# A change to a kernel

A Trainium2 kernel in raw Bass. Each change is traced through the code before it is run; then its result is given, and at the end why.

## The inputs

From the reference program:

~~~python
D_MODEL = 1024
BATCH = 1
SEQ = 512
DEPTH = 1
F32 = jnp.float32
CHUNK = 64
N_BRANCH = 4
BRANCH_WIDTH = D_MODEL
EPS = 1e-6
SSM_HEAD_DIM = 64
SSM_HEADS = BRANCH_WIDTH // SSM_HEAD_DIM
SSM_GROUPS = 4
SSM_STATE = 128
SSM_CONV = 4
SSM_XBC = BRANCH_WIDTH + 2 * SSM_GROUPS * SSM_STATE
LRU_BLOCKS = 16
LRU_BLOCK = BRANCH_WIDTH // LRU_BLOCKS
LRU_CONV = 4
LRU_C = 8.0
RET_HEADS = 8
RET_QK_DIM = 64
RET_V_DIM = BRANCH_WIDTH // RET_HEADS
RET_QK = RET_HEADS * RET_QK_DIM
ROPE_BASE = 10000.0
RWKV_HEAD = 64
RWKV_HEADS = BRANCH_WIDTH // RWKV_HEAD
RWKV_W_LORA = 64
RWKV_A_LORA = 64
RWKV_G_LORA = 128
RWKV_IN = 3 * BRANCH_WIDTH + RWKV_W_LORA + RWKV_A_LORA + RWKV_G_LORA
RWKV_LN_EPS = 64e-5
D_FF = 256 * ((8 * D_MODEL // 3 + 255) // 256)
FFN_CONV = 3
IN_SPLITS = (BRANCH_WIDTH, SSM_XBC, SSM_HEADS,
             BRANCH_WIDTH, BRANCH_WIDTH,
             RET_QK, RET_QK, BRANCH_WIDTH, BRANCH_WIDTH,
             RWKV_IN,
             N_BRANCH * D_MODEL)
def setup_inputs(seed=0):
    out = dict(first_inputs(seed))
    for name, value in second_inputs(seed + 1).items():
        if name != "x":
            out[name + "_2"] = value
    return out
def setup_inputs(seed=0):
    import zlib
    import numpy as np
    out = dict(_drawn_inputs(seed))
    spreads = {}
    factors = {'c_2': 8.0,
     'ctx_2': 8.0,
     'c_ctx_2': 8.0,
     'w_mod_2': 8.0,
     'b_mod_2': 8.0,
     'norm_mix_2': 8.0,
     'norm_ffn_2': 8.0,
     'w_in_2': 8.0,
     'conv_qkv_2': 8.0,
     'a_log_2': 8.0,
     'dt_bias_2': 8.0,
     'gdn_norm_2': 8.0,
     'na_rpb_2': 8.0,
     'w_out_2': 8.0,
     'w_router_2': 8.0,
     'w_gate_2': 8.0,
     'w_up_2': 8.0,
     'w_down_2': 8.0}
    for name, (base, spread) in spreads.items():
        noise = np.random.default_rng([zlib.crc32(name.encode()), seed]).standard_normal(out[name].shape)
        drawn = base * np.exp(spread * noise) if base else spread * noise
        out[name] = __import__('jax').numpy.asarray(drawn.astype(out[name].dtype))
    for name, factor in factors.items():
        out[name] = (out[name] * factor).astype(out[name].dtype)
    return out
~~~

## The kernel

This version passes the check below. Parts that the changes do not touch are left out, as marked.

~~~python
from contextlib import ExitStack
import numpy as np
import concourse.bass as bass
from concourse import mybir
F32 = mybir.dt.float32
ALU = mybir.AluOpType
ACT = mybir.ActivationFunctionType
AX = mybir.AxisListType
P = 128
D = 1024
KT = D // P
T = 512
TT = T // P
HT = T // 2
EPS = 1e-6
CHUNK = 64
FF = 2816
FT = FF // P
CTX = 256
PLANES = 90
H_PL = 0
MRG_PL = 8
RING_PL = 16
RING = 6
WORK = RING_PL + 2 * RING
# ... lines 26 to 90 left out
    both = lambda m: np.concatenate([m[:64, :64], m[:64, :64]], axis=0).astype(np.float32)
# ... lines 92 to 113 left out
class Chain:
    def __init__(self, sem):
        self.sem, self.n = sem, 0
    def __call__(self, eng, ins):
        self.n += 1
        ins.then_inc(self.sem, 1)
        eng.wait_ge(self.sem, self.n)
class Core:
    def __init__(self, nc, ctx, dram):
# ... lines 123 to 129 left out
        self.ps = ctx.enter_context(nc.psum_tensor("ps", [P, 8, 512], F32))
        self.loaded = [self.sem(f"loaded{i}") for i in range(RING)]
        self.piece_done = self.sem("piece_done")
        self.pieces = 0
        self.ahead = 0
        self.plan, self.planned = [], 0
        self.act_evac = self.sem("act_evac")
        self.dve_evac = self.sem("dve_evac")
# ... lines 138 to 140 left out
        self.st_mul, self.st_cop, self.st_sumd, self.st_sump, self.st_asm, self.st_t = (
            self.sem(f"halves_{x}") for x in ("product", "copied", "sum_dve", "sum_pool", "assembled", "turned"))
        self.n_mul = self.n_cop = self.n_sumd = self.n_sump = self.n_asm = self.n_t = 0
        self.dve_chain = Chain(self.sem("dve_chain"))
        self.act_chain = Chain(self.sem("act_chain"))
        self.pool_chain = Chain(self.sem("pool_chain"))
        self.rms = [self.sem(f"rms_{s}") for s in ("squared", "summed", "inverse", "root", "ready")]
# ... lines 148 to 150 left out
    def sb(self, name, n):
        return self.ctx.enter_context(self.nc.sbuf_tensor(name, [P, n], F32))
    def sem(self, name):
        s = (self.phases or self.ctx).enter_context(self.nc.semaphore(name))
        if self.phases:
            self.used.append(s)
        return s
# ... lines 158 to 165 left out
    def pl(self, i, n=1):
        return self.arena[:, i * T:(i + n) * T]
    def col(self, name, i=0, n=1):
        a = COL_AT[name] + i
        return self.params[:, a:a + n]
    def const(self, name, n=None):
        a = CONST_AT[name]
        return self.cst[:, a:a + (n or dict(CONSTS)[name])]
    def bank(self, b):
        return self.ps[:, b, :]
def load_phase(k, moves, done=None):
    done = done or k.sem(f"moved{k.nc.next_id()}")
    with k.nc.Block() as block:
        @block.sync
        def _(sp):
            for dst, src in moves:
                sp.dma_start(dst, src).then_inc(done, 16)
            sp.wait_ge(done, 16 * len(moves))
def plan(k, step, *args, ring=False, **more):
# ... lines 185 to 197 stand in the diff
                    break
                if later is experts_phase:
                    following = [expert_source(k, *piece) for piece in expert_order()[:RING]]
                    break
            more = dict(more, following=following)
        step(*args, **more)
    k.plan.clear()
def load_following(k, sp, following):
    for i, src in enumerate(following):
        g = k.pieces_end + i
        if g >= RING:
            sp.wait_ge(k.piece_done, g - RING + 1)
        sp.dma_start(k.pl(RING_PL + 2 * (g % RING), 2)[:, :src.shape[-1]], src).then_inc(k.loaded[g % RING], 16)
class Fill:
    def __init__(self, k, fills, banks, tag):
        self.k, self.fills, self.banks = k, fills, banks
        self.piece0, self.ahead = k.pieces, k.ahead
        self.out = k.sem(f"{tag}_fill_out")
        self.step = 0
        k.pieces_end = k.pieces = self.piece0 + len(fills)
    def sync(self, sp, following):
        k = self.k
        for i, (src, _, _) in enumerate(self.fills):
# ... lines 221 to 223 left out
            if g >= RING:
                sp.wait_ge(k.piece_done, g - RING + 1)
            sp.dma_start(k.pl(RING_PL + 2 * (g % RING), 2), src).then_inc(k.loaded[g % RING], 16)
        load_following(k, sp, following)
    def products(self, pe, count):
        k = self.k
        for _ in range(min(count, KT * len(self.fills) - self.step)):
            i, q = divmod(self.step, KT)
            g = self.piece0 + i
            if q == 0:
                pe.wait_ge(k.loaded[g % RING], 16 * (g // RING + 1))
# ... lines 235 to 239 left out
            if q == KT - 1:
                ins.then_inc(k.piece_done, 1)
            self.step += 1
    def evict(self, act, i, func):
        k = self.k
        act.wait_ge(k.piece_done, self.piece0 + i + 1)
        k.nc.scalar.activation(self.fills[i][2], k.bank(self.banks[i % len(self.banks)]), func).then_inc(self.out, 1)
def job(pieces, rhs, eng, dst, m=P, n=T, **more):
    return dict(pieces=pieces, rhs=rhs, eng=eng, dst=dst, m=m, n=n, **more)
def wtile(w, i, kt=KT):
    return [(w[i, :, a * P:min(a + 8, kt) * P], a, min(8, kt - a)) for a in range(0, kt, 8)]
def project_phase(k, jobs, following=(), beside=None, moves=(), ahead=None, side=None, halves=None, afterwards=None, tail=None):
# ... lines 252 to 254 left out
    piece0, a0, d0, c0, q0 = k.pieces, k.n_act, k.n_dve, k.n_conv, k.n_post
    last_piece, evac, na, nd, nconv, npost, np_ = [], [], 0, 0, 0, 0, 0
# ... lines 257 to 276 left out
    pieces = [p for j in jobs for p in j["pieces"]]
    k.pieces_end = piece0 + np_
# ... lines 279 to 284 left out
    def slot(g):
        return k.pl(RING_PL + 2 * (g % RING), 2)
    with nc.Block() as block:
# ... lines 288 to 351 left out
        def _(act):
            if ahead is not None:
                ahead.act(act)
            for i, j in enumerate(jobs):
                if j.get("raw") is not None:
                    nc.scalar.activation(j["raw"], j["raw"], ACT.Sigmoid).then_inc(k.post_done, 1)
                if j["eng"] == "A":
# ... lines 359 to 369 left out
                    if j.get("signal"):
                        act.wait_ge(k.act_evac, evac[i][1])
# ... lines 372 to 378 left out
                elif tail is not None:
                    act.wait_ge(*evac[i])
# ... lines 381 to 384 left out
        def _(dve):
            link = lambda ins: k.dve_chain(dve, ins)
            def take(i, j):
                dve.wait_ge(k.piece_done, last_piece[i])
                src, dst, n = k.bank(i % BANKS)[0:j["m"], 0:j["n"]], j["dst"], j["n"]
                if j.get("taps"):
# ... lines 391 to 399 left out
                    ins.then_inc(k.dve_evac, 1)
                    if j.get("post"):
                        dve.wait_ge(k.dve_evac, evac[i][1])
                        nc.vector.engine_nop().then_inc(k.conv_done, 1)
                    if j.get("mul") is not None:
                        dve.wait_ge(k.dve_evac, evac[i][1])
                        dve.wait_ge(k.post_done, j["needs_n"])
                        link(nc.vector.tensor_tensor(j["mul"], j["mul"], dst, ALU.mult))
                elif j.get("gate") is not None:
                    if j.get("needs_n"):
                        dve.wait_ge(k.post_done, j["needs_n"])
                    if j["first"]:
                        nc.vector.tensor_tensor(dst, src, j["gate"], ALU.mult).then_inc(k.dve_evac, 1)
                    else:
                        nc.vector.tensor_tensor(j["gate"], src, j["gate"], ALU.mult).then_inc(k.dve_evac, 1)
                        dve.wait_ge(k.dve_evac, evac[i][1])
                        link(nc.vector.tensor_tensor(dst, dst, j["gate"], ALU.add))
                elif j.get("times") is not None:
                    nc.vector.tensor_tensor(dst, src, j["times"], ALU.mult).then_inc(k.dve_evac, 1)
                elif j.get("scale") is not None:
                    nc.vector.scalar_tensor_tensor(out=dst, in0=src, scalar=j["scale"], in1=j["add"], op0=ALU.mult,
                                                   op1=ALU.add).then_inc(k.dve_evac, 1)
                else:
                    nc.vector.tensor_tensor(dst, src, j["add"], ALU.add).then_inc(k.dve_evac, 1)
            if ahead is not None:
                ahead.dve(dve)
            for i, j in enumerate(jobs):
                if j["eng"] == "D":
                    take(i, j)
                if side is not None:
                    side.dve(dve, i)
    k.pieces += np_
    k.ahead = len(following)
    k.n_act += na
# ... lines 434 to 439 stand in the diff
        self.sums = sums
        self.c1, self.c7 = (k.pl(copies[0])[:, n * HT:(n + 1) * HT] for n in range(2))
    def x(self, s, i, n):
        v = self.k.pl(s["x"], KT).rearrange("p (q t) -> p q t", t=T)
        return v[:, 4 * i:4 * i + 4, n * HT:(n + 1) * HT]
    def t(self, s, n):
        return self.k.pl(s["t"][n] if isinstance(s["t"], tuple) else s["t"] + 2 * n, 2).rearrange("p (q t) -> p q t", t=HT)
    def sum_plane(self, s, n):
        return self.k.pl(self.sums[(4 * s + n) % len(self.sums)])
def fast_phase(k, jobs, h, following=(), beside=None, moves=(), ahead=None, afterwards=None, tail=None, side=None):
    nc = k.nc
    piece0 = k.pieces
    pieces = [j["pieces"][0] for j in jobs]
    assert all(len(j["pieces"]) == 1 for j in jobs)
    np_ = len(pieces)
    k.pieces_end = piece0 + np_
# ... lines 456 to 459 left out
    a0, d0, q0 = k.n_act, k.n_dve, k.n_post
# ... lines 461 to 480 left out
    for u in h.units:
        if u[0] == "S":
            _, i, n = u
            at = [free.pop(0) for _ in range(4)]
# ... lines 485 to 488 left out
        else:
            _, i = u
            at = free.pop(0)
# ... lines 492 to 494 left out
    product = lambda u, n: (k.st_mul, mul0 + 5 * u["s"] + 1 + ("P1", "P5", "P7", "P6", "P2").index(n))
    closing = lambda u, n: (k.piece_done, piece0 + u["i"] + 1 + ("P3", "P4").index(n))
    copied = lambda u: (k.st_cop, cop0 + u["s"] + 1)
    put_together = lambda u, n: (k.st_asm, asm0 + 5 * u["s"] + 1 + ("Q", "U3", "C22", "C12", "C21").index(n))
    turned = lambda u, n: (k.st_t, t0 + 4 * u["set"] + 1 + ("T1", "T3", "T2", "T4").index(n))
    def summed(u, n):
# ... lines 501 to 505 left out
    def slot(g):
        return k.pl(RING_PL + 2 * (g % RING), 2)
    def part(u, m, i):
        return slot(piece0 + u["i"] + m)[:, i * T:(i + 1) * T]
    def weights_in(eng, u, m):
        g = piece0 + u["i"] + m
        eng.wait_ge(k.loaded[g % RING], 16 * (g // RING + 1))
    plane = lambda u, n: h.sum_plane(u["s"], ("S1", "S3", "S2", "S4").index(n))
# ... lines 514 to 516 left out
        before = splits[u["s"] - 1] if u["s"] else None
# ... lines 518 to 534 left out
            vec.tensor_tensor(plane(u, n), plane(u, "S1"), part(u, 0, 0), ALU.subtract).then_inc(sem, 1)
# ... lines 536 to 540 left out
            vec.tensor_tensor(plane(u, n), part(u, 0, 1), plane(u, "S2"), ALU.subtract).then_inc(sem, 1)
    with nc.Block() as block:
# ... lines 543 to 565 left out
        def _(pool):
            if beside is not None:
                beside(pool)
            if h.pool:
                for n in ("S1", "S3"):
                    sum_op(pool, nc.gpsimd, splits[0], n, k.st_sump)
                for u in splits[1:]:
                    sum_op(pool, nc.gpsimd, u, "S1", k.st_sump)
                    sum_op(pool, nc.gpsimd, u, "S3", k.st_sump)
            if afterwards is not None:
                afterwards(pool)
        @block.tensor
        def _(pe):
            def halved(u, n, lhs, rhs, first=True):
                b = u["banks"][n][0]
                for q in range(4):
                    last = nc.tensor.matmul(k.bank(b)[:, 0:HT], lhs[:, q * P:(q + 1) * P], rhs[:, q, :], start=(first and q == 0), stop=(q == 3),
                                            skip_group_check=True)
# ... lines 584 to 708 left out
        def _(dve):
            link = lambda ins: k.dve_chain(dve, ins)
            started = set()
            def turn(n, only=None):
# ... lines 713 to 735 left out
            def finish(u, m):
# ... lines 737 to 771 left out
                elif j.get("scale") is not None:
                    nc.vector.scalar_tensor_tensor(out=dst, in0=src, scalar=j["scale"], in1=j["add"], op0=ALU.mult,
                                                   op1=ALU.add).then_inc(k.dve_evac, 1)
                else:
                    nc.vector.tensor_tensor(dst, src, j["add"], ALU.add).then_inc(k.dve_evac, 1)
# ... lines 777 to 788 left out
            for ui, u in enumerate(units):
                later = None
                for v in units[ui + 1:ui + (4 if u["kind"] == "S" else 2)]:
                    if v["kind"] == "S" and v["s"] not in summed_units:
                        later = v
# ... lines 794 to 811 left out
                dve.wait_ge(*product(u, "P6"))
                dve.wait_ge(*copied(u))
                nc.vector.tensor_tensor(h.c1, bank("P6"), h.c1, ALU.add).then_inc(k.st_asm, 1)
                dve.wait_ge(*put_together(u, "Q"))
                nc.vector.tensor_tensor(h.c7, bank("P7"), h.c1, ALU.add).then_inc(k.st_asm, 1)
                dve.wait_ge(*put_together(u, "U3"))
                nc.vector.tensor_tensor(raw(u, 1)[:, HT:T], bank("P5"), h.c7, ALU.add).then_inc(k.st_asm, 1)
# ... lines 819 to 822 left out
                dve.wait_ge(*closing(u, "P3"))
                nc.vector.tensor_tensor(raw(u, 0)[:, HT:T], bank("P3"), h.c1, ALU.add).then_inc(k.st_asm, 1)
                if later:
                    sums_late(later)
                finish(u, 0)
                dve.wait_ge(*closing(u, "P4"))
                nc.vector.tensor_tensor(raw(u, 1)[:, 0:HT], bank("P4"), h.c1, ALU.add).then_inc(k.st_asm, 1)
                finish(u, 1)
    k.pieces += np_
    k.ahead = len(following)
    k.n_act += na
    k.n_dve += nd
    k.n_post += npost
    k.n_mul += 5 * ns
    k.n_cop += ns
    k.n_sumd += (2 if h.pool else 4) * ns
    k.n_sump += 2 * ns if h.pool else 0
# ... lines 840 to 851 stand in the diff
        if self.shift is not None:
            self.scaled = self.k.sem(f"norm_scaled{self.base}")
    def sync(self, sp):
        pass
    def sync_later(self, sp):
        pass
    def ready_at(self, c):
        return self.ready, self.base * KT + c + 1
    def act(self, act):
        nc = self.k.nc
        for c in range(0 if self.early else KT):
            self.square(act, c)
        act.wait_ge(self.inverse, self.base + 1)
        nc.scalar.activation(self.rt, self.inv, ACT.Sqrt).then_inc(self.root, 1)
        if self.shift is not None:
            for c in range(KT):
                act.wait_ge(self.scaled, c + 1)
                nc.scalar.activation(self.dst(c), self.dst(c), ACT.Identity, bias=self.shift(c)).then_inc(self.ready, 1)
    def square(self, act, c):
        self.src_in(act, c)
        self.k.nc.scalar.activation(self.sq(c), self.src(c), ACT.Square).then_inc(self.squared, 1)
    def add(self, pe, c):
        pe.wait_ge(self.squared, self.base * KT + c + 1)
        ins = self.k.nc.tensor.matmul(self.sums, self.k.const("ones"), self.sq(c), start=(c == 0), stop=(c == KT - 1), skip_group_check=True)
        if c == KT - 1:
            ins.then_inc(self.summed, 1)
# ... lines 878 to 882 left out
    def dve(self, dve):
        nc = self.k.nc
        link = lambda ins: self.k.dve_chain(dve, ins)
        dve.wait_ge(self.summed, self.base + 1)
# ... lines 887 to 889 left out
        for c in range(KT):
            self.src_in(dve, c)
            ins = nc.vector.scalar_tensor_tensor(out=self.dst(c), in0=self.src(c), scalar=self.weight(c), in1=self.rt, op0=ALU.mult, op1=ALU.mult)
            ins.then_inc(self.ready if self.shift is None else self.scaled, 1)
class HeadNorm:
    def __init__(self, k, planes, gates, weight, scratch):
        self.k, self.planes, self.gates, self.weight = k, planes, gates, weight
        self.sq = lambda c: k.pl(scratch + c)
        self.rows = k.pl(scratch + 4)[0:4, :]
    def begin(self):
        self.squared, self.summed, self.inverse, self.root, self.spread, self.used, self.ready = (
            self.k.sem(f"ln_{x}") for x in ("squared", "summed", "inverse", "root", "spread", "used", "ready"))
# ... lines 902 to 907 left out
    def act(self, act):
        nc = self.k.nc
        for c in range(4):
            nc.scalar.activation(self.sq(c), self.planes[c], ACT.Square).then_inc(self.squared, 1)
# ... lines 912 to 975 left out
class TwoNorms:
    def __init__(self, k, last, first, acc, weights):
        self.k, self.last, self.first, self.acc, self.weights = k, last, first, acc, weights
        first.src_in = lambda eng, c: eng.wait_ge(*last.ready_at(c))
        self.ready_at = first.ready_at
# ... lines 981 to 1000 left out
        for step in self.weights:
# ... lines 1002 to 1005 left out
        ins = k.nc.tensor.matmul(out[:, n:n + 1], k.pl(acc, 16)[:, i * P:(i + 1) * P], k.const("ones")[:, 0:1], start=True, stop=True)
# ... lines 1007 to 1011 left out
    link = lambda ins: k.dve_chain(dve, ins)
# ... lines 1013 to 1025 left out
    link(nc.vector.scalar_tensor_tensor(out=x, in0=y, scalar=2.0, in1=x, op0=ALU.mult, op1=ALU.add))
# ... lines 1027 to 1031 left out
def mamba_phase(k, z, xs, bt, ct, w, fills=(), following=()):
# ... lines 1033 to 1058 left out
    with nc.Block() as block:
        @block.sync
        def _(sp):
            fill.sync(sp, following)
# ... lines 1063 to 1099 left out
        def _(pe):
# ... lines 1101 to 1109 left out
            for n in range(8):
                i, part = n // 2, n % 2
# ... lines 1112 to 1160 left out
        def _(pool):
            for c in range(8):
                pool.wait_ge(y_out, c + 1)
                k.pool_chain(pool, nc.gpsimd.tensor_tensor(k.pl(y0 + c), k.pl(y0 + c), k.pl(z + c), ALU.mult))
        @block.vector
        def _(dve):
# ... lines 1167 to 1185 left out
            for n in range(8):
                i, part = n // 2, n % 2
# ... lines 1188 to 1207 left out
    k.ahead = len(following)
    return y0
def lru_phase(k, gate, xc, r, i, th, fills=(), following=()):
    nc = k.nc
    pl = k.pl
# ... lines 1213 to 1219 left out
        def _(sp):
            fill.sync(sp, following)
        @block.tensor
        def _(pe):
            fill.products(pe, KT * len(fills))
        @block.gpsimd
        def _(pool):
            for c in range(8):
                nc.gpsimd.tensor_tensor(pl(i + c), pl(i + c), pl(xc + c), ALU.mult).then_inc(x_ok, 1)
            for c in range(8):
                pool.wait_ge(h_ok, c + 1)
                k.pool_chain(pool, nc.gpsimd.tensor_tensor(pl(gate + c), pl(gate + c), pl(xc + c), ALU.mult))
# ... lines 1232 to 1260 left out
    k.ahead = len(following)
def head_norm_steps(k, block, y, sq, rows, heads, eps, tag, finish, start=0):
    nc = k.nc
    pl = k.pl
# ... lines 1265 to 1270 left out
    def _(pe):
# ... lines 1272 to 1275 left out
        for c in range(8):
            pe.wait_ge(sqd, c + 1)
            lhs = two_[:, 14 - 2 * c:30 - 2 * c] if two else one[:, 7 - c:15 - c]
# ... lines 1279 to 1281 left out
        for c in range(8):
            if c >= 2:
                pe.wait_ge(used, c - 1)
            lhs = k.const("pairsel")[0:16, c * P:(c + 1) * P] if two else k.const("sel")[0:8, c * P:(c + 1) * P]
            nc.tensor.matmul(k.bank(c % 2), lhs, v, start=True, stop=True).then_inc(spread, 1)
    @block.scalar
    def _(act):
        for c in range(8):
            act.wait_ge(cen, c + 1)
            nc.scalar.activation(pl(sq + c), pl(y + c), ACT.Square).then_inc(sqd, 1)
        act.wait_ge(inv, 1)
        nc.scalar.activation(v, v, ACT.Sqrt).then_inc(root, 1)
    @block.vector
    def _(dve):
        link = lambda ins: k.dve_chain(dve, ins)
# ... lines 1297 to 1308 left out
def ret_phase(k, q, kk, v, g, y, cos, sin, table, w):
    nc = k.nc
    pl = k.pl
# ... lines 1312 to 1316 left out
    tmp = pl(w + 5)
    planes = [q + c for c in range(4)] + [kk + c for c in range(4)]
# ... lines 1319 to 1363 left out
        def _(act):
            for h in range(8):
                act.wait_ge(y_ok, h + 1)
                nc.scalar.activation(pl(y + h), k.bank(6 + h % 2), ACT.Copy).then_inc(y_out, 1)
    def finish(dve, link, c):
        link(nc.vector.scalar_tensor_tensor(out=pl(y + c), in0=pl(y + c), scalar=k.col("ret_norm", c), in1=pl(g + c), op0=ALU.mult, op1=ALU.mult))
    with nc.Block() as block:
        head_norm_steps(k, block, y, v, pl(w + 6), 8, EPS, "rn", finish)
def rwkv_lora_phase(k, kk, sg, a, lora, weights, norm, w):
    nc = k.nc
    pl = k.pl
    sq = lambda c: pl(w + c)
    squared, summed, rooted, made, used = (k.sem(f"v_{s}") for s in ("squared", "summed", "rooted", "made", "used"))
# ... lines 1377 to 1380 left out
        def _(pe):
            for c in range(8):
                pe.wait_ge(squared, c + 1)
                ins = nc.tensor.matmul(k.bank(6)[0:16, :], pair[:, 14 - 2 * c:30 - 2 * c], sq(c), start=(c == 0), stop=(c == 7))
            ins.then_inc(summed, 1)
            for n in range(16):
                if n >= 6:
                    pe.wait_ge(used, n - 5)
                nc.tensor.matmul(k.bank(n % 6), pl(weights + 2 * (n % 2), 2)[:, (n // 2) * P:(n // 2 + 1) * P], pl(lora), start=True, stop=True).then_inc(made, 1)
        @block.scalar
        def _(act):
            for c in range(8):
                nc.scalar.activation(sq(c), pl(kk + c), ACT.Square, scale=k.col("rwkv_k_k", c)).then_inc(squared, 1)
            act.wait_ge(summed, 1)
            nc.scalar.activation(rows, k.bank(6)[0:16, :], ACT.Sqrt).then_inc(rooted, 1)
            for n in range(16):
                act.wait_ge(made, n + 1)
                dst, bias = (pl(sg + n // 2), "rwkv_w0") if n % 2 == 0 else (pl(a + n // 2), "rwkv_a0")
                nc.scalar.activation(dst, k.bank(n % 6), ACT.Sigmoid, bias=k.col(bias, n // 2)).then_inc(used, 1)
        @block.vector
        def _(dve):
            dve.wait_ge(rooted, 1)
            k.dve_chain(dve, nc.vector.tensor_scalar(rows, rows, 1e-12, None, ALU.max))
            k.dve_chain(dve, nc.vector.reciprocal(rows, rows))
def rwkv_core_phase(k, r, kk, v, sg, a, norm, hs, w, last=()):
    nc = k.nc
    pl = k.pl
    at_plane = [w + n for n in range(16)] + [MRG_PL + n for n in range(8)] + [RING_PL + n for n in range(12)]
    own = lambda n: pl(at_plane[n])
    LT, LM, X, XT, Y = (lambda p, n=n: own(5 * (p % 2) + n) for n in range(5))
# ... lines 1411 to 1415 left out
    S = lambda n: ST[:, (n % 4) * P:(n % 4 + 1) * P]
    HS = pl(hs)[:, 0:P]
    cell = lambda h, i: slice(256 * h + 64 * i, 256 * h + 64 * i + 64)
    half = lambda q: slice(64 * q, 64 * q + 64)
# ... lines 1420 to 1430 left out
    before = lambda p: k.small[:, EC - 1 + 8 * p:EC + 7 + 8 * p].rearrange("p (i q) -> p i q", q=2)
# ... lines 1432 to 1444 left out
    cen_ok, sq_ok, inv_ok, root_ok, norm_ok, turned, weighed, rk_ok, bonus_in, bonus_ok, added = (
# ... lines 1446 to 1458 left out
    slot = lambda n: pl(a + 2 * n if n < 4 else sg + 2 * (n - 4), 2)
# ... lines 1460 to 1473 left out
    with nc.Block() as block:
        @block.sync
        def _(sp):
            sp.wait_ge(b_made, PAIRS * len(B))
            for n, (src, _) in enumerate(last):
                sp.dma_start(slot(n), src).then_inc(gate_in[n], 16)
        @block.tensor
        def _(pe):
            def products(l, r, b):
                for i in range(TT):
                    for h, q in ((0, 0), (1, 1), (1, 0), (0, 1)):
                        t = chunk(i, q)
                        ins = nc.tensor.matmul(k.bank(b + h)[half(q), 64 * i:64 * i + 64], l[half(h), t], r[half(h), t], start=True, stop=True)
                return ins
# ... lines 1488 to 1500 left out
            def turn(src, b, by):
                for i in range(TT):
                    t = slice(i * P, (i + 1) * P)
                    if by is None:
                        ins = nc.tensor.transpose(k.bank(b)[:, t], src[:, t], k.const("ident"))
                    else:
                        ins = nc.tensor.matmul(k.bank(b)[:, t], src[:, t], by, start=True, stop=True)
                return ins
# ... lines 1509 to 1906 left out
        def _(dve):
            for step in steps:
                k.dve_chain(dve, step())
def attention_phase(k, q, kt, v, kc, vc, y, w, w2, acc, ffn_weight):
    nc = k.nc
    pl = k.pl
# ... lines 1913 to 1931 left out
        def _(sp):
            for m, (h, i) in enumerate(heads):
                if m >= 4:
                    sp.wait_ge(s_used, m - 3)
                for r in range(2):
                    row = 2 * i + r
                    sp.dma_start(B(m)[64 * r:64 * r + 64, :], k.dram["rpb"][h, :, (7 - row) * 64:(15 - row) * 64]).then_inc(b_in[m % 4], 16)
# ... lines 1939 to 1950 left out
            def turn(m):
                pe.wait_ge(p_ok, m + 1)
                if m >= 1:
                    pe.wait_ge(two_out, m)
                if m >= 2:
                    pe.wait_ge(four_out, m - 1)
                for j in range(6):
                    dst = two[:, j * P:(j + 1) * P] if j < 2 else four(m)[:, (j - 2) * P:(j - 1) * P]
                    ins = nc.tensor.transpose(dst, Sx(m)[:, j * P:(j + 1) * P], k.const("ident"))
                ins.then_inc(t_ok, 1)
# ... lines 1961 to 2017 left out
        def _(pool):
            for m in range(2 * UNITS):
                pool.wait_ge(r_ok, m + 1)
                nc.gpsimd.tensor_scalar(Sx(m), Sx(m), total(m), None, ALU.mult).then_inc(p_ok, 1)
# ... lines 2022 to 2045 left out
    def __init__(self, k, ab, cp, sp0):
        self.k, self.ab, self.sp0 = k, ab, sp0
        self.col = k.pl(cp)
        self.g, self.beta, self.cum = (self.arr(c) for c in (C_G, C_BETA, C_GC))
        self.s = [k.pl(sp0)[:, 48 * n:48 * n + 48] for n in range(3)]
        self.na, self.back = k.pl(sp0)[:, 144:152], k.pl(sp0)[:, 160:208]
        self.rows, self.sums16 = k.pl(sp0 + 1)[0:48, 0:256], k.pl(sp0 + 1)[0:48, 256:272]
        self.ends = k.pl(sp0 + 2)
        self.in_ok, self.sig, self.e_ready, self.e_done, self.g_ok = (k.sem(f"c_{x}") for x in ("in_ok", "sig", "e_ready", "e_done", "g_ok"))
        self.rows_in, self.rows_ok, self.cols_ok, self.back_ok, self.flip_ok = (
            k.sem(f"c_{x}") for x in ("rows_in", "rows_ok", "cols_ok", "back_ok", "flip_ok"))
        self.gc_ok, self.end_in, self.end_ok, self.exps = (k.sem(f"c_{x}") for x in ("gc_ok", "end_in", "end_ok", "exps"))
# ... lines 2058 to 2098 left out
        link = lambda ins: k.dve_chain(dve, ins)
# ... lines 2100 to 2117 left out
        before = sums16.rearrange("p (q b) -> p q b", b=4)[:, :, 0:3].unsqueeze(3).broadcast_to([48, 4, 3, 16])
# ... lines 2119 to 2128 left out
        for half in range(2):
# ... lines 2130 to 2139 left out
    def __init__(self, k, hc, weight, shift, qk, ck, ab, cp, at):
        self.k, self.hc, self.weight, self.shift, self.qk, self.ck, self.ab = k, hc, weight, shift, qk, ck, ab
        pl = k.pl
        self.sq = lambda c: pl(at["sq"] + c % 4)
        self.ctx_sq = lambda c: pl(at["ctx_sq"], 4)[:, c * CTX:(c + 1) * CTX]
        self.inv, self.rt = (pl(at["ctx_inv"])[:, n * CTX:(n + 1) * CTX] for n in range(2))
        self.q_rows, self.k_rows = pl(at["q_rows"])[0:8, :], pl(at["k_rows"])[0:4, 0:CTX]
        self.turn, self.cos, self.sin = pl(at["turn"]), pl(at["cos"]), pl(at["sin"])
        self.at_columns = ab, cp, at["columns"]
    def begin(self, jobs, moved, count):
        k = self.k
        self.jobs, self.moved, self.moves = jobs, moved, count
        self.columns = GdnColumns(k, *self.at_columns)
        sem = lambda name: k.sem(f"side_{name}")
        self.c_squared, self.c_summed, self.c_inverse, self.c_root, self.c_ready = (sem(f"c_{x}") for x in ("squared", "summed", "inverse", "root", "ready"))
        self.q_squared, self.q_summed, self.q_inverse, self.q_root = (sem(f"q_{x}") for x in ("squared", "summed", "inverse", "root"))
        self.q_turned, self.q_turn_used, self.q_spread, self.q_used = (sem(f"q_{x}") for x in ("turned", "turn_used", "spread", "used"))
# ... lines 2157 to 2239 left out
        link = lambda ins: k.dve_chain(dve, ins)
# ... lines 2241 to 2276 left out
def gdn_phase(k, q, kv, ctx_kv, cp, y, planes, late, fills):
    nc = k.nc
    pl = k.pl
# ... lines 2280 to 2283 left out
    at = iter(planes)
    take = lambda n: [pl(next(at)) for _ in range(n)]
    A_SET = [take(5) for _ in range(2)]
    LT, LM, X, XT, Y = (lambda g, n=n: A_SET[g % 2][n] for n in range(5))
# ... lines 2288 to 2290 left out
    S = lambda n, d: S_[2 * (n % 2) + d]
# ... lines 2292 to 2312 left out
    after = lambda g: k.const(("strictTC", "strictC")[direction(g)])
# ... lines 2314 to 2342 left out
    banks_of, users, turn, last_user = {}, {}, 0, {}
    for step in ORDER:
# ... lines 2345 to 2350 left out
    m_made, m_act, m_dve = (k.sem(f"g_m_{x}") for x in ("made", "act", "dve"))
    a_made, a_act, a_dve = (k.sem(f"g_a_{x}") for x in ("made", "act", "dve"))
# ... lines 2353 to 2376 left out
        def _(sp):
            sp.wait_ge(xv_ok, 2 * 4 + 2)
            sp.wait_ge(lm_ok, 5 * 4 + 5)
            sp.wait_ge(*out_at("QK", 5))
            for n, (src, _, _) in enumerate(fills):
                sp.dma_start(fill_planes[n], src).then_inc(fill_in, 16)
# ... lines 2383 to 2790 left out
        def _(sp):
            loads(sp)
# ... lines 2793 to 2815 left out
        def _(act):
            act.wait_ge(sub_ok, 1)
            nc.scalar.activation(lg, lg, ACT.Exp).then_inc(e_ok, 1)
            for n in range(8):
                act.wait_ge(h_ok, n + 1)
                nc.scalar.activation(htv[:, n // 2, (n % 2) * 512:(n % 2) * 512 + 512], k.bank(4 + n % 4), ACT.Copy).then_inc(h_out, 1)
# ... lines 2822 to 2857 left out
def experts_phase(k, lg, slot_t, ht, sel, xe, hid, hid_t, ye, gt, x, scale, late, norm, out, following=()):
    nc = k.nc
    pl = k.pl
# ... lines 2861 to 2863 left out
    SLOTS = EARLY + len(late)
    late_in = [k.sem(f"e_late_in{i}") for i in range(len(late))]
    def slot(g):
        n = (g - base) % SLOTS
        if n < RING:
            return k.pl(RING_PL + 2 * ((base + n) % RING), 2)
        return k.pl(k.spare[n - RING] if n < EARLY else late[n - EARLY], 2)
    def loaded(g):
        n, turn = (g - base) % SLOTS, (g - base) // SLOTS
# ... lines 2873 to 2879 left out
    k.pieces_end = base + len(order)
    H = lambda p: pl(hid + 2 * (p % 2), 2)
    HT = lambda p: pl(hid_t + 2 * (p % 2), 2)
    Y = lambda u: pl(ye + 2 * (u % 3), 2)
# ... lines 2884 to 2891 left out
    with nc.Block() as block:
# ... lines 2893 to 2906 left out
        def _(pe):
# ... lines 2908 to 2927 left out
            def turn(u):
                pe.wait_ge(hid_ok, u + 1)
                if u >= 1:
                    pe.wait_ge(sc_out, 8 * min(u, PAIRS - 2))
                    pe.wait_ge(t_out, u)
                for f in range(8):
                    ins = nc.tensor.transpose(k.bank(4 + f // 4)[:, (f % 4) * P:(f % 4 + 1) * P], H(u)[:, f * P:(f + 1) * P], k.const("ident"))
                ins.then_inc(t_ok, 1)
# ... lines 2936 to 3004 left out
        def _(act):
# ... lines 3006 to 3013 left out
            def turned(u):
# ... lines 3015 to 3072 left out
    k.ahead = 0
def mod_products(k, acc, parts, slots):
# ... lines 3075 to 3102 left out
def order(k, dr, out, stage):
    if True:
        nc = k.nc
        pl = k.pl
        H = lambda c: pl(H_PL + c)
        start = FirstNorm(k, lambda c: pl(MRG_PL + c), H, lambda c: k.col("norm_mix", c), WORK + 44 - KT)
        def dump(first, n=8):
# ... lines 3110 to 3112 left out
        def convs(first, n, dst, wname, bname, taps, post=None, c0=0, nch=None):
# ... lines 3114 to 3122 left out
        def paired(n, first=0, lead=0, s=0):
# ... lines 3124 to 3126 left out
        def merge_filled(y, m, planes, raw, halves, moves=(), ahead=None):
            js = []
            for c in range(KT):
                g = pl(planes[c])
                js.append(job(wtile(dr["w_branch"], 8 * m + c), lambda q: pl(y + q), "D", pl(MRG_PL + c), gate=g,
                              first=(m == 0), raw=g if raw else None))
            plan(k, project_phase, k, js, moves=moves, ahead=ahead, halves=halves)
        def merge(y, m, halves, gates=WORK, moves=()):
            js = []
            for c in range(0, KT, 2):
                for i in (c, c + 1):
                    js.append(job(wtile(dr["w_in"], W_GATE + 8 * m + i), H, "A", pl(gates + i), func=ACT.Sigmoid, signal=True))
                for i in (c, c + 1):
                    js.append(job(wtile(dr["w_branch"], 8 * m + i), lambda q: pl(y + q), "D", pl(MRG_PL + i), gate=pl(gates + i),
                                  first=(m == 0), needs=len(js) - 2))
# ... lines 3142 to 3146 left out
        plan(k, project_phase, k, js, beside=rest_of_consts(k), ahead=start,
             halves=halved(paired(24, lead=2) + [("C", 24)], [H_PL], [WORK + 46], [WORK + 54 + n for n in range(8)] + [WORK + 24]))
        gates = [w + 22 + n for n in range(5)] + [bt, ct, bt + 1]
        plan(k, mamba_phase, k, z, xs, bt, ct, w, fills=gate_fills(0, gates))
# ... lines 3151 to 3167 left out
        plan(k, lru_phase, k, g, xc, r, i, th, fills=gate_fills(1, range(WORK + 44, WORK + 52)))
# ... lines 3169 to 3178 left out
        plan(k, project_phase, k, js, halves=halved(paired(8) + [("C", 8 + i) for i in range(8)] + paired(8, 16), [H_PL], [WORK + 8],
                                                    [WORK + 44 + n for n in range(9)]))
# ... lines 3181 to 3192 left out
        plan(k, project_phase, k, js, moves=[(dr["spill"][c], pl(MRG_PL + c)) for c in range(8)]
             + [(pl(w, 2), dr["lora_w"]), (pl(w + 2, 2), dr["lora_a"])],
             halves=halved(paired(26), [H_PL], [WORK + 24], [WORK + 32 + n for n in range(7)] + [WORK + 47, WORK + 48]))
        plan(k, rwkv_lora_phase, k, kk, sg, aa, lora, w, rows, w + 4)
        plan(k, rwkv_core_phase, k, rr, kk, vv, sg, aa, rows, lora, w, ring=True,
             last=[f[:2] for f in gate_fills(3, [0] * 8)[:5]])
# ... lines 3199 to 3203 left out
        X = WORK
# ... lines 3205 to 3210 left out
        plan(k, project_phase, k, js, halves=halved(paired(4) + [("C", 4 + i) for i in range(3)] + paired(4, 7), [WORK + 8], [WORK + 32],
                                                    [WORK + 40 + n for n in range(9)]), moves=[(pl(X + c), dr["x"][c * P:(c + 1) * P, :]) for c in range(KT)])
        plan(k, k.retire)
        ffn_norm = NormThenSilu(k, lambda c: pl(X + c), H, lambda c: k.col("norm_ffn", c), WORK + 8, early=True)
        plan(k, project_phase, k, [job(wtile(dr["w_out"], c), lambda q: pl(MRG_PL + q), "D", pl(X + c), add=pl(X + c)) for c in range(KT)],
             halves=halved(paired(8), [MRG_PL], [WORK + 16], [WORK + 24 + n for n in range(9)]), afterwards=k.clear_retired, tail=ffn_norm)
        plan(k, k.reuse_retired)
        if stage == "mixed":
            return dump(X)
        hid, tmp, acc = WORK + 18, WORK + 40, WORK + 41
        js = []
        t = lambda c: [(k.col("ffn_conv_w", (2 - s) * 44 + c), s) for s in range(3)]
        for c in range(0, FT, 2):
            for i in (c, c + 1):
                js.append(job(wtile(dr["ffn_up"], FT + i), H, "D", pl(hid + i), taps=t(FT + i),
                              bias=k.col("ffn_conv_b", FT + i), post=silu))
            for i in (c, c + 1):
                js.append(job(wtile(dr["ffn_up"], i), H, "D", pl(tmp), taps=t(i), bias=k.col("ffn_conv_b", i),
                              mul=pl(hid + i), needs=len(js) - 2))
# ... lines 3230 to 3238 stand in the diff
    H = lambda c: pl(H_PL + c)
    mod = lambda part, c, who=0: k.mods[:, 2 * (8 * part + c) + who:2 * (8 * part + c) + who + 1]
    mods = lambda part, who: k.mods[:, 16 * part + who:16 * part + 16:2]
    SH1, SC1, GT1, SH2, SC2, GT2 = range(6)
    wl, wc, wf = (k.mods[:, 96 + 8 * n:104 + 8 * n] for n in range(3))
    mul = lambda o, part, who, name: (lambda: nc.vector.scalar_tensor_tensor(out=o, in0=mods(part, who), scalar=1.0,
                                                                             in1=k.col(name, 0, 8), op0=ALU.add, op1=ALU.mult))
    two = TwoNorms(k, last_norm,
                   Norm(k, lambda c: pl(X + c), H, lambda c: wl[:, c:c + 1], WORK + 18, shift=lambda c: mod(SH1, c)),
                   acc, [mul(wl, SC1, 0, "norm_mix_2"), mul(wc, SC1, 1, "norm_mix_2")])
    Hc = lambda c: pl(MRG_PL, 4)[:, c * CTX:(c + 1) * CTX]
    GQ, GATE, NQ, NKK, NV = WORK + 8, WORK + 20, WORK + 24, WORK + 28, WORK + 32
    CK, NKC, NVC, Y, w = WORK + 36, WORK + 40, WORK + 42, WORK + 44, WORK + 52
    ab = k.small[:, 128:128 + 96].rearrange("p (t m) -> p t m", m=16)
    half = lambda base, c: pl(base + c // 2)[:, (c % 2) * CTX:(c % 2 + 1) * CTX]
    vt = pl(NV, 4).rearrange("p (t c) -> p t c", c=T)
# ... lines 3255 to 3269 left out
    plan(k, project_phase, k, js, ahead=two, side=side,
         halves=Halves(k, [("C", i) for i in range(22)] + [("S", i, 0) for i in range(22, 34, 2)] + [("C", i) for i in range(34, len(js))],
                       [dict(x=H_PL, t=(NV, NV + 2, w + 1, w + 3))], [w + 9, Y, NKC, MRG_PL + 4, MRG_PL + 5], [w + 7]),
         moves=[(Hc(c), dr["ctx"][c * P:(c + 1) * P, :]) for c in range(KT)] + [(pl(cos), dr["cos2"]), (pl(sin), dr["sin2"])])
# ... lines 3274 to 3291 left out
    ht, ye, sel, xe, gt, hid = WORK + 16, WORK + 8, WORK + 14, WORK + 24, WORK + 28, WORK + 32
# ... lines 3293 to 3301 left out
def layout(a):
# ... lines 3303 to 3339 left out
    first = np.clip(q - 8, 0, 48)
# ... lines 3341 to 3380 left out
~~~

## The check

Each version is built for the chip and then run in the instruction-level simulator with its race detector on. The run must end, and the outputs must be finite and agree with the reference within bounds. A version can fail by a data race, a semaphore race, a deadlock, NaN or inf, wrong values, a read of memory that it has not written, or a refusal by the build. The simulator fills memory that was never written with NaN and refuses most reads of bytes that still belong to an earlier tile.

## Change 1, to the kernel above

~~~diff
--- before.py
+++ after.py
@@ -185,13 +185,16 @@
     k.plan.append((step, args, more, ring))
 def run_plan(k):
     for n, (step, args, more, _) in enumerate(k.plan):
-        if step is project_phase or step is experts_phase or "fills" in more:
+        if step is project_phase or step is down_phase or step is experts_phase or "fills" in more:
             following = []
             for later, a, extra, ring in k.plan[n + 1:]:
                 if ring:
                     break
                 if later is project_phase:
                     following = [p[0] for j in a[1] for p in j["pieces"]][:RING]
+                    break
+                if later is down_phase:
+                    following = down_pieces(a[1])[:RING]
                     break
                 if "fills" in extra:
                     following = [f[0] for f in extra["fills"]][:RING]
@@ -434,6 +437,190 @@
     k.n_dve += nd
     k.n_conv += nconv
     k.n_post += npost
+def down_pieces(jobs):
+    return [jobs[c + m]["pieces"][p][0] for c in range(0, len(jobs), 2) for p in range(len(jobs[0]["pieces"])) for m in range(2)]
+def down_phase(k, jobs, planes, turned, sums, copies, following=(), beside=None, tail=None):
+    nc = k.nc
+    piece0, d0 = k.pieces, k.n_dve
+    counts = [p[2] // 2 for p in jobs[0]["pieces"]]
+    first = [p[1] for p in jobs[0]["pieces"]]
+    NP = len(counts)
+    PAIRS_ = len(jobs) // 2
+    STEPS = PAIRS_ * NP
+    pieces = down_pieces(jobs)
+    k.pieces_end = piece0 + len(pieces)
+    made, summed, turn_ok, copied, mixed = (k.sem(f"down_{x}") for x in ("made", "summed", "turned", "copied", "mixed"))
+    c1, c7 = (k.pl(copies)[:, n * HT:(n + 1) * HT] for n in range(2))
+    PRODUCTS = ("P1", "P2", "P5", "P7", "P6", "P3", "P4")
+    FREES = {"P3": 1, "P4": 2}
+    SUMS = ("S1", "S3", "S2", "S4")
+    TURNS = ("T3", "T1", "T2", "T4")
+    def product(s, n):
+        if n in FREES:
+            return k.piece_done, piece0 + 2 * s + FREES[n]
+        return made, 5 * s + PRODUCTS.index(n) + 1
+    def sum_in(s, n):
+        return summed, 4 * s + SUMS.index(n) + 1
+    def turn_in(p, n):
+        return turn_ok, 4 * p + TURNS.index(n) + 1
+    def slot(g):
+        return k.pl(RING_PL + 2 * (g % RING), 2)
+    def weights_in(eng, s, m):
+        g = piece0 + 2 * s + m
+        eng.wait_ge(k.loaded[g % RING], 16 * (g // RING + 1))
+    def part(s, m, i):
+        n = counts[s % NP] * P
+        return slot(piece0 + 2 * s + m)[:, i * n:(i + 1) * n]
+    def plane(s, n):
+        at = (4 * s + SUMS.index(n)) % len(sums)
+        return k.pl(sums[at])[:, 0:counts[s % NP] * P]
+    def x(p, i, n):
+        v = k.pl(planes + first[p] + counts[p] * i, counts[p]).rearrange("p (q t) -> p q t", t=T)
+        return v[:, :, n * HT:(n + 1) * HT]
+    def t(p, n):
+        if n == "T1":
+            return x(p, 0, 1)
+        return k.pl(turned[n][p], 2)[:, 0:counts[p] * HT].rearrange("p (q t) -> p q t", t=HT)
+    def half(u, n):
+        h = 7 * (u % 2) + PRODUCTS.index(n)
+        return k.bank(h // 2)[:, (h % 2) * HT:(h % 2 + 1) * HT]
+    def opens(u, n):
+        h = 7 * (u % 2) + PRODUCTS.index(n)
+        return h % 2 == 0 or PRODUCTS.index(n) == 0
+    evac = lambda c: (k.dve_evac, d0 + c + 1)
+    USED_BY = {"S1": "P5", "S3": "P7", "S2": "P6", "S4": "P3"}
+    with nc.Block() as block:
+        @block.sync
+        def _(sp):
+            for i, src in enumerate(pieces):
+                g = piece0 + i
+                if i < k.ahead:
+                    continue
+                if g >= RING:
+                    sp.wait_ge(k.piece_done, g - RING + 1)
+                sp.dma_start(slot(g)[:, :src.shape[-1]], src).then_inc(k.loaded[g % RING], 16)
+            load_following(k, sp, following)
+        if beside is not None:
+            block.gpsimd(beside)
+        @block.tensor
+        def _(pe):
+            def products(s, n, lhs, rhs):
+                u, p = divmod(s, NP)
+                for q in range(counts[p]):
+                    ins = nc.tensor.matmul(half(u, n), lhs[:, q * P:(q + 1) * P], rhs[:, q, :], start=(p == 0 and q == 0 and opens(u, n)),
+                                           stop=(p == NP - 1 and q == counts[p] - 1), skip_group_check=True)
+                ins.then_inc(k.piece_done if n in FREES else made, 1)
+            for s in range(STEPS):
+                u, p = divmod(s, NP)
+                if p == 0 and u >= 2:
+                    pe.wait_ge(*evac(2 * u - 3))
+                weights_in(pe, s, 0)
+                products(s, "P1", part(s, 0, 0), x(p, 0, 0))
+                products(s, "P2", part(s, 0, 1), x(p, 1, 0))
+                pe.wait_ge(*sum_in(s, "S1"))
+                pe.wait_ge(*turn_in(p, "T1"))
+                products(s, "P5", plane(s, "S1"), t(p, "T1"))
+                pe.wait_ge(*sum_in(s, "S3"))
+                products(s, "P7", plane(s, "S3"), t(p, "T3"))
+                pe.wait_ge(*sum_in(s, "S2"))
+                pe.wait_ge(*turn_in(p, "T2"))
+                products(s, "P6", plane(s, "S2"), t(p, "T2"))
+                pe.wait_ge(*sum_in(s, "S4"))
+                products(s, "P3", plane(s, "S4"), x(p, 1, 1))
+                pe.wait_ge(*turn_in(p, "T4"))
+                weights_in(pe, s, 1)
+                products(s, "P4", part(s, 1, 1), t(p, "T4"))
+                if tail is not None and u >= 1 and p == 0:
+                    tail.add(pe, 2 * u - 2)
+                    tail.add(pe, 2 * u - 1)
+            if tail is not None:
+                tail.add(pe, 2 * PAIRS_ - 2)
+                tail.add(pe, 2 * PAIRS_ - 1)
+        @block.scalar
+        def _(act):
+            for u in range(PAIRS_):
+                act.wait_ge(*product(NP * u + NP - 1, "P1"))
+                if u >= 1:
+                    act.wait_ge(*evac(2 * u - 1))
+                nc.scalar.activation(c1, half(u, "P1"), ACT.Copy).then_inc(copied, 1)
+                if tail is not None:
+                    for c in (2 * u, 2 * u + 1):
+                        act.wait_ge(*evac(c))
+                        tail.square(act, c)
+        @block.vector
+        def _(dve):
+            link = lambda ins: k.dve_chain(dve, ins)
+            add = lambda o, a, b: nc.vector.tensor_tensor(o, a, b, ALU.add)
+            take = lambda o, a, b: nc.vector.tensor_tensor(o, a, b, ALU.subtract)
+            def sums_of(s, n):
+                at = 4 * s + SUMS.index(n) - len(sums)
+                if at >= 0:
+                    dve.wait_ge(*product(at // 4, USED_BY[SUMS[at % 4]]))
+                if n in ("S1", "S3"):
+                    weights_in(dve, s, 1)
+                if n == "S1":
+                    add(plane(s, n), part(s, 1, 0), part(s, 1, 1)).then_inc(summed, 1)
+                if n == "S3":
+                    weights_in(dve, s, 0)
+                    take(plane(s, n), part(s, 0, 0), part(s, 1, 0)).then_inc(summed, 1)
+                if n == "S2":
+                    dve.wait_ge(*sum_in(s, "S1"))
+                    take(plane(s, n), plane(s, "S1"), part(s, 0, 0)).then_inc(summed, 1)
+                if n == "S4":
+                    dve.wait_ge(*sum_in(s, "S2"))
+                    take(plane(s, n), part(s, 0, 1), plane(s, "S2")).then_inc(summed, 1)
+            def turn(p, n):
+                if n == "T3":
+                    take(t(p, n), x(p, 1, 1), x(p, 0, 1)).then_inc(turn_ok, 1)
+                if n == "T1":
+                    dve.wait_ge(*turn_in(p, "T3"))
+                    take(t(p, n), x(p, 0, 1), x(p, 0, 0)).then_inc(turn_ok, 1)
+                if n == "T2":
+                    dve.wait_ge(*turn_in(p, "T1"))
+                    take(t(p, n), x(p, 1, 1), t(p, "T1")).then_inc(turn_ok, 1)
+                if n == "T4":
+                    dve.wait_ge(*turn_in(p, "T2"))
+                    take(t(p, n), x(p, 1, 0), t(p, "T2")).then_inc(turn_ok, 1)
+            def put_together(u):
+                s = NP * u + NP - 1
+                dst = lambda m, n: jobs[2 * u + m]["dst"][:, n * HT:(n + 1) * HT]
+                dve.wait_ge(copied, u + 1)
+                link(add(dst(0, 0), dst(0, 0), c1))
+                dve.wait_ge(*product(s, "P2"))
+                link(add(dst(0, 0), half(u, "P2"), dst(0, 0)))
+                dve.wait_ge(*product(s, "P5"))
+                link(add(dst(0, 1), half(u, "P5"), dst(0, 1)))
+                link(add(dst(1, 1), half(u, "P5"), dst(1, 1)))
+                dve.wait_ge(*product(s, "P6"))
+                link(add(c1, half(u, "P6"), c1))
+                link(add(c7, half(u, "P7"), c1))
+                link(add(dst(0, 1), dst(0, 1), c1))
+                link(add(dst(1, 1), dst(1, 1), c7))
+                link(add(dst(1, 0), dst(1, 0), c7))
+                dve.wait_ge(*product(s, "P3"))
+                add(dst(0, 1), half(u, "P3"), dst(0, 1)).then_inc(k.dve_evac, 1)
+                dve.wait_ge(*product(s, "P4"))
+                add(dst(1, 0), half(u, "P4"), dst(1, 0)).then_inc(k.dve_evac, 1)
+                dve.wait_ge(*evac(2 * u + 1))
+            for s in range(STEPS + 1):
+                if s < NP:
+                    turn(s, "T3")
+                    turn(s, "T1")
+                if s < STEPS:
+                    sums_of(s, "S1")
+                    sums_of(s, "S3")
+                if s < NP:
+                    turn(s, "T2")
+                if s < STEPS:
+                    sums_of(s, "S2")
+                    sums_of(s, "S4")
+                if s < NP:
+                    turn(s, "T4")
+                if s >= 1 and s % NP == 0:
+                    put_together(s // NP - 1)
+    k.pieces += len(pieces)
+    k.ahead = len(following)
+    k.n_dve += len(jobs)
 class Halves:
     def __init__(self, k, units, sets, sums, copies, pool=True):
         self.k, self.units, self.sets, self.pool = k, units, sets, pool
@@ -840,12 +1027,12 @@
     k.n_asm += 5 * ns
     k.n_t += 4 * len(h.sets)
 class Norm:
-    def __init__(self, k, src, dst, weight, scratch, bank=7, n=T, shift=None, early=False):
+    def __init__(self, k, src, dst, weight, scratch, bank=7, n=T, shift=None, early=False, squares=KT):
         self.k, self.src, self.dst, self.weight, self.shift, self.n, self.early = k, src, dst, weight, shift, n, early
         self.base = k.n_rms
         k.n_rms += 1
         self.sums = k.bank(bank)[:, 0:n]
-        self.sq = lambda c: k.pl(scratch + c)[:, 0:n]
+        self.sq = lambda c: k.pl(scratch + c % squares)[:, 0:n]
         self.inv, self.rt = k.pl(scratch + KT)[:, 0:n], k.pl(scratch + KT + 1)[:, 0:n]
         self.squared, self.summed, self.inverse, self.root, self.ready = k.rms
     def begin(self):
@@ -3230,9 +3417,10 @@
         up = Halves(k, [u for i in range(0, 40, 4) for u in (("C", i), ("C", i + 1), ("S", i + 2, 0))] + [("C", i) for i in range(40, 44)], [dict(x=H_PL, t=WORK + 8)], [MRG_PL + 4 + n for n in range(4)] + [WORK + 59], [WORK + 60],
                     pool=False)
         plan(k, project_phase, k, js, beside=mod_products(k, acc, range(0, 4), 2), ahead=ffn_norm, halves=up)
-        last_norm = Norm(k, lambda c: pl(X + c), lambda c: pl(X + c), lambda c: k.col("norm_final", c), WORK + 8, early=True)
-        plan(k, project_phase, k, [job(wtile(dr["ffn_down"], c, FT), lambda q: pl(hid + q), "D", pl(X + c), add=pl(X + c)) for c in range(KT)],
-             beside=mod_products(k, acc, range(4, 6), 4), tail=last_norm)
+        last_norm = Norm(k, lambda c: pl(X + c), lambda c: pl(X + c), lambda c: k.col("norm_final", c), WORK + 8, early=True, squares=2)
+        plan(k, down_phase, k, [job(wtile(dr["ffn_down"], c, FT), lambda q: pl(hid + q), "D", pl(X + c)) for c in range(KT)], hid,
+             dict(T2=(H_PL, H_PL + 2, WORK + 10), T3=(H_PL + 4, H_PL + 6, WORK + 12), T4=(MRG_PL + 4, MRG_PL + 6, WORK + 14)),
+             [tmp] + [acc + n for n in range(16, 20)], acc + 20, beside=mod_products(k, acc, range(4, 6), 2), tail=last_norm)
         second_block(k, dr, out, stage, X, dump, acc, last_norm)
 def second_block(k, dr, out, stage, X, dump, acc, last_norm):
     nc, pl = k.nc, k.pl
~~~

### Trace

1. The diff, hunk by hunk.
 - `run_plan` gains `down_phase` both as a step that takes `following` and as a later step whose first pieces are prefetched.
 - `down_pieces` and `down_phase` are new. They touch the weight ring, `piece_done`, `dve_evac`, five new semaphores, PSUM banks 0 to 6 by half banks, the turned planes, five sum planes and one copies plane.
 - `Norm` gains `squares`, which wraps the square planes.
 - The ffn_down call moves to `down_phase`, with `squares=2` and `mod_products(..., 2)`.

2. Shapes. FT = 22, so `wtile` gives pieces of 8, 8 and 6 tiles. Then `counts` = 4, 4, 3 and `first` = 0, 8, 16. NP = 3, PAIRS_ = 4, STEPS = 12, with 24 pieces. `part` of the last piece is 3*128 = 384 columns wide, two of which fill its 768. `x(2,1,n)` begins at plane hid+19 and ends at hid+21. A turned tile is at most 4*256 = 1024 columns, which is two planes. The shapes fit.

3. Prefetch order. `a[1]` of the planned call is the job list, since the arguments are `k, jobs, hid, ...`. `down_pieces` gives p0m0, p0m1, p1m0 and so on, and the same list is indexed by `2*s + m`. `if i < k.ahead: continue` skips what is already loaded. Consistent.

4. Is the algebra right? S1 = A21+A22, S3 = A11-A21, S2 = S1-A11, S4 = A12-S2. T3 = B22-B12, T1 = B12-B11 in place, T2 = B22-T1. T4 = B21-T2 is the negative of the usual T4, and P4 is added in `dst(1, 0)`, so the sign closes. C11 = P1+P2; C12 = P1+P6+P5+P3; C21 = P1+P6+P7+P4; C22 = P1+P6+P7+P5. `put_together` adds exactly these onto x. B12, overwritten by T1, is read earlier only by T3, and `dve.wait_ge(*turn_in(p, "T3"))` orders that.

5. Semaphore counts. PE issues P1, P2, P5, P7, P6 with `made` and P3, P4 with `piece_done`, matching the indices in `PRODUCTS`. At s = 0, P6 is `made` 5 and P4 is `piece_done` piece0+2; at s = 11, P6 is 60. DVE order S1, S3, S2, S4 and T3, T1, T2, T4 matches `SUMS` and `TURNS`. Piece 6 waits for `piece_done` of piece 0, given by P3(0). P3 follows PE's wait on S4, so all DVE reads of slot m=0 have ended; the m=1 slot is read by S1 and S3, which are earlier still. The ring closes.

6. Five sum planes. Index 4s+5 overwrites S1(s) by S3(s+1), which waits for P5(s). S4(s+1) overwrites S2(s) after P6(s). The DVE read of S2(s) by S4(s) completes before the `summed` value that S2(s+1) waits for. Ordered.

7. Deadlock? Iteration s=3 issues sums for step 3 and then `put_together(0)`, which needs only PE step 2 and ACT's copy. PE at u=2 waits `evac(1)`, which that call supplies. `tail.add(0)` at step 3 waits on squares that need `evac(0)`, also from that call. Sums for step 4 need only products through step 3, which precede the adds. No cycle.

8. Square planes wrap at 2: does square(2) overwrite plane 0 under `add(0)`? ACT waits `evac(2)`, which comes after P3(5). `add(0)` was issued at step 3, and the Trainium skill states that matmuls complete in program order. Closed.

9. Planes. WORK = 28; the highest is acc+20 = WORK+61 = 89, inside 90. Squares take WORK+8 and 9, turned tiles WORK+10 to 15, inverse and root WORK+16 and 17, hid WORK+18 to 39. The slots of `mod_products` are left out; nothing printed overlaps them for certain. DVE ops take one PSUM input each and the dtype is fp32, which is legal.

10. PSUM flags. `h = 7 * (u % 2) + index`. Unit 0 places P1,P2 in bank 0, P5,P7 in bank 1, P6,P3 in bank 2, and P4 in the low half of bank 3. Unit 1 puts P1 in the high half of bank 3 and the rest in banks 4 to 6. `opens` starts only the first half issued in a bank, and unit 1's P1 starts bank 3 after P4(2) has finished accumulating. So no open partial sum loses its bits, and the values are right.

11. Does an engine read a bank while PE writes its other half? Take unit 0, step 2. ACT does `act.wait_ge(*product(NP * u + NP - 1, "P1"))`, that is `made` ≥ 11, then copies `half(0,"P1")`, columns 0 to 255 of bank 0. PE's next instructions, with no wait between, are `products(s, "P2", ...)`, writing columns 256 to 511 of bank 0. Nothing in PE's stream waits for `copied`. The two accesses cover the same 128 partitions and the same bank.

12. The same shape recurs. DVE reads P5 in bank 1 after `made` 13 while P7 may write bank 1; whether it meets depends on how late DVE is, since it first issues step 3 sums. At u=1 there is no `evac` wait, as `if p == 0 and u >= 2` excludes it. So P1(3) may write bank 3 while `put_together(0)` reads P4 from bank 3. At u=2, P4(6) can write bank 3 with no wait on ACT's copy of unit 1's P1.

13. Does that matter when the bytes differ? The Trainium skill on PSUM says a TensorE write and a ScalarE or VectorE access to one bank and quadrant collide even at disjoint columns, and that the hardware does not arbitrate. It asks for guarding by bank. The printed `halved` in `fast_phase` writes only `k.bank(b)[:, 0:HT]`, which is compatible with keeping products in separate banks, though its bank waits are left out.

14. Weighing. Algebra, ring, sums, turns, square planes and flags close. The open fault is bank sharing. The first certain instance is ACT's copy of P1 from bank 0 against PE's P2 into bank 0, with no ordering and adjacent in time; bank 3 across units comes next. The forecast is a reported PSUM bank conflict, a data race. The remaining doubt is whether the detector works by bank or only by bytes; by bytes this version would likely pass.

Verdict before the run: it fails with a data race (chance of passing: 35 in 100).

### Result

The version failed with a data race.

~~~text
PsumBankConflict: PSUM bank conflict (core 0): Activation READ(ps) and the earlier PE WRITE(ps) both use PSUM bank 0, partitions 0-31, and nothing orders them: the earlier instruction is PE instruction #6798 and engine Activation is only synchronized with PE instructions through #6795.
Prior Instruction I-16048 :  PE Matmult out=[dt.float32@ps_set+256:[[4096, 128], [1, 256]]] in=[dt.float32@arena_set+34304:[[46080, 128], [1, 256]], dt.float32@arena_set+10880:[[46080, 128], [1, 128]]] start_tensor_calc=False stop_tensor_calc=True tile_size=(128, 128) tile_position=(0, 0)  update:S[down_made]++1
Current Instruction I-16405 : ACT Activation wait:S[down_made]>=11 out=[dt.float32@arena_set+45568:[[46080, 128], [1, 256]]] in=[dt.float32@ps_set:[[4096, 128], [1, 256]], 0, 1, 0] func=ActivationFunctionType.Copy  update:S[down_copied]++1
~~~

## Trying a fix

Steps 11 and 12 of the trace found it. Activation #16405, waiting for `down_made` 11, reads columns 0 to 255 of bank 0, while PE #6798 writes `ps_set+256`, P2's half of bank 0; PE is ordered only through #6795. A repair needs one product per bank and a release before each unit.

~~~diff
--- before.py
+++ after.py
@@ -482,10 +482,6 @@
             return x(p, 0, 1)
         return k.pl(turned[n][p], 2)[:, 0:counts[p] * HT].rearrange("p (q t) -> p q t", t=HT)
-    def half(u, n):
-        h = 7 * (u % 2) + PRODUCTS.index(n)
-        return k.bank(h // 2)[:, (h % 2) * HT:(h % 2 + 1) * HT]
-    def opens(u, n):
-        h = 7 * (u % 2) + PRODUCTS.index(n)
-        return h % 2 == 0 or PRODUCTS.index(n) == 0
+    def half(n):
+        return k.bank(PRODUCTS.index(n))[:, 0:HT]
     evac = lambda c: (k.dve_evac, d0 + c + 1)
     USED_BY = {"S1": "P5", "S3": "P7", "S2": "P6", "S4": "P3"}
@@ -508,11 +504,11 @@
                 u, p = divmod(s, NP)
                 for q in range(counts[p]):
-                    ins = nc.tensor.matmul(half(u, n), lhs[:, q * P:(q + 1) * P], rhs[:, q, :], start=(p == 0 and q == 0 and opens(u, n)),
+                    ins = nc.tensor.matmul(half(n), lhs[:, q * P:(q + 1) * P], rhs[:, q, :], start=(p == 0 and q == 0),
                                            stop=(p == NP - 1 and q == counts[p] - 1), skip_group_check=True)
                 ins.then_inc(k.piece_done if n in FREES else made, 1)
             for s in range(STEPS):
                 u, p = divmod(s, NP)
-                if p == 0 and u >= 2:
-                    pe.wait_ge(*evac(2 * u - 3))
+                if p == 0 and u >= 1:
+                    pe.wait_ge(*evac(2 * u - 1))
                 weights_in(pe, s, 0)
                 products(s, "P1", part(s, 0, 0), x(p, 0, 0))
@@ -543,5 +539,5 @@
                 if u >= 1:
                     act.wait_ge(*evac(2 * u - 1))
-                nc.scalar.activation(c1, half(u, "P1"), ACT.Copy).then_inc(copied, 1)
+                nc.scalar.activation(c1, half("P1"), ACT.Copy).then_inc(copied, 1)
                 if tail is not None:
                     for c in (2 * u, 2 * u + 1):
@@ -588,18 +584,18 @@
                 link(add(dst(0, 0), dst(0, 0), c1))
                 dve.wait_ge(*product(s, "P2"))
-                link(add(dst(0, 0), half(u, "P2"), dst(0, 0)))
+                link(add(dst(0, 0), half("P2"), dst(0, 0)))
                 dve.wait_ge(*product(s, "P5"))
-                link(add(dst(0, 1), half(u, "P5"), dst(0, 1)))
-                link(add(dst(1, 1), half(u, "P5"), dst(1, 1)))
+                link(add(dst(0, 1), half("P5"), dst(0, 1)))
+                link(add(dst(1, 1), half("P5"), dst(1, 1)))
                 dve.wait_ge(*product(s, "P6"))
-                link(add(c1, half(u, "P6"), c1))
-                link(add(c7, half(u, "P7"), c1))
+                link(add(c1, half("P6"), c1))
+                link(add(c7, half("P7"), c1))
                 link(add(dst(0, 1), dst(0, 1), c1))
                 link(add(dst(1, 1), dst(1, 1), c7))
                 link(add(dst(1, 0), dst(1, 0), c7))
                 dve.wait_ge(*product(s, "P3"))
-                add(dst(0, 1), half(u, "P3"), dst(0, 1)).then_inc(k.dve_evac, 1)
+                add(dst(0, 1), half("P3"), dst(0, 1)).then_inc(k.dve_evac, 1)
                 dve.wait_ge(*product(s, "P4"))
-                add(dst(1, 0), half(u, "P4"), dst(1, 0)).then_inc(k.dve_evac, 1)
+                add(dst(1, 0), half("P4"), dst(1, 0)).then_inc(k.dve_evac, 1)
                 dve.wait_ge(*evac(2 * u + 1))
             for s in range(STEPS + 1):
~~~

Seven products now take banks 0 to 6, and `tail` keeps bank 7. PE opens unit u only after `evac(2 * u - 1)`, which follows all DVE reads of unit u-1 and, through `copied`, the ACT copy. The new wait could deadlock, but `put_together(u - 1)` needs only products before step 3u, and the sums DVE issues before it need no more. What remains is a fault hidden behind the first, such as a plane of the left-out `mod_products`. Chance of passing: 86 in 100.

The patched version passed the check.

The pass confirms that giving each product its own bank and releasing the banks per unit ends the conflict; the patched version was not run on a chip, and no hunk ran alone. It cures the fault. "A repair needs one product per bank" is too strong: ACT waiting for P2 would order the reported pair. It gives up the half-bank packing and the overlap of unit u's first products with `put_together(u - 1)`.

## Why change 1 failed

The rule is the one on the Trainium skill's PSUM page: a TensorE write and a ScalarE or VectorE access to one bank and quadrant collide even at disjoint columns, so an order is needed per bank and quadrant. Here every access covers all four quadrants. Before the change ffn_down ran in `project_phase`, whose printed `take` reads one whole product, `k.bank(i % BANKS)`, after `dve.wait_ge(k.piece_done, last_piece[i])`.

A chip could be harmed too, where the two accesses meet in time: that page measures error 1004 and mostly wrong data for colliding reads.

The trace in hindsight. Step 11 decided it, and the run bears it out.

Step 12 has one false example: "DVE reads P5 in bank 1 after `made` 13 while P7 may write bank 1". Before `put_together(0)`, DVE issues S2 of step 3, where `at` = 4*3+2-5 = 9. That waits `product(2, "P7")`, so P7 is finished. The real DVE siblings went unnamed: P6 read against P3's write in bank 2 (unit 0), P3 read against P4's write in bank 6 (unit 1), and P2 read against P5's write in bank 4 (unit 3, where no sums of a next step come first); no run reported them.

Step 12's bank 3 overlaps follow from the printed waits, though no run reported them either. The patched version has none of these pairs, since no two products share a bank.

The result settles step 14's doubt: for two engines in one PSUM bank and quadrant the detector goes by bank, not by bytes.

To carry over. When a change packs two products into one PSUM bank, check that each ScalarE or VectorE access to it is ordered, one way or the other, against every TensorE write to that bank in the quadrants it touches, not only against those to its own columns. Count waits met earlier on the reading engine before naming a pair.
